# Fixed GpSimd issue order for the operand sums and norm accumulations around ffn_up, with the S and B21 pools moved

A Trainium2 kernel in Tile, reviewed for correctness before it was run.

## The reference

~~~python
import math
import jax, jax.numpy as jnp
from jax import lax
import numpy as np
D_MODEL = 1024
BATCH = 1
SEQ = 1024
DEPTH = 2
N_A = DEPTH // 2
N_B = DEPTH - N_A
CHUNK = 128
D_GATE = D_MODEL
N_GROUPS = 8
GROUP_DIM = D_GATE // N_GROUPS
N_HEADS = 8
HEAD_DIM = 64
V_DIM = 2 * HEAD_DIM
QK_WIDTH = N_HEADS * 2 * HEAD_DIM
V_WIDTH = N_HEADS * V_DIM
Q_BLOCK = 128
D_FF = int(math.ceil(8 * D_MODEL / 3 / 256) * 256)
EPS = 1e-6
kernel_name = "yoco_gmlp_diffattn_alibi_swiglu"
def _alibi_slopes(n):
    return np.array([2.0 ** (-8.0 * (i + 1) / n) for i in range(n)], dtype=np.float32)
def _lambda_init(layer_idx):
    return 0.8 - 0.6 * math.exp(-0.3 * layer_idx)
def rms_norm(x, g):
    xf = x.astype(jnp.float32)
    y = xf * lax.rsqrt(jnp.mean(xf * xf, axis=-1, keepdims=True) + EPS)
    return (y * g.astype(jnp.float32)).astype(x.dtype)
def layer_norm_gain(x, g):
    xf = x.astype(jnp.float32)
    mu = jnp.mean(xf, axis=-1, keepdims=True)
    var = jnp.mean(jnp.square(xf - mu), axis=-1, keepdims=True)
    return ((xf - mu) * lax.rsqrt(var + EPS) * g.astype(jnp.float32)).astype(x.dtype)
def swiglu(h, w_gu, w_down):
    gu = h @ w_gu
    g, u = jnp.split(gu, 2, axis=-1)
    return (jax.nn.silu(g) * u) @ w_down
def gmlp_mixer(h, w_in, v_gain, w_sp, b_sp, w_out):
    B, S, _ = h.shape
    uv = jax.nn.gelu(h @ w_in)
    u, v = jnp.split(uv, 2, axis=-1)
    v = layer_norm_gain(v, v_gain)
    v = v.reshape(B, S // CHUNK, CHUNK, N_GROUPS, GROUP_DIM)
    causal = jnp.tril(jnp.ones((CHUNK, CHUNK), dtype=w_sp.dtype))
    z = jnp.einsum('gts,bcsgd->bctgd', w_sp * causal, v)
    z = z + b_sp.T[None, None, :, :, None]
    return (u * z.reshape(B, S, D_GATE)) @ w_out
def shared_kv(x, g, w_kv):
    B, S, _ = x.shape
    kv = rms_norm(x, g) @ w_kv
    k = kv[..., :QK_WIDTH].reshape(B, S, N_HEADS, 2, HEAD_DIM).transpose(0, 2, 3, 1, 4)
    v = kv[..., QK_WIDTH:].reshape(B, S, N_HEADS, V_DIM).transpose(0, 2, 1, 3)
    return k, v
def diff_attention(h, k, v, w_q, lam_vecs, subln, w_o, lambda_init):
    B, S, _ = h.shape
    n_blk = S // Q_BLOCK
    q = (h @ w_q).reshape(B, S, N_HEADS, 2, HEAD_DIM)
    q = q.reshape(B, n_blk, Q_BLOCK, N_HEADS, 2, HEAD_DIM).transpose(1, 0, 3, 4, 2, 5)
    lf = lam_vecs.astype(jnp.float32)
    lam = jnp.exp(jnp.sum(lf[0] * lf[1])) - jnp.exp(jnp.sum(lf[2] * lf[3])) + lambda_init
    slopes = jnp.asarray(_alibi_slopes(N_HEADS))
    scale = HEAD_DIM ** -0.5
    kf = k.astype(jnp.float32)
    vf = v.astype(jnp.float32)
    key_pos = jnp.arange(S, dtype=jnp.int32)
    def block(args):
        qb, bi = args
        q_pos = bi * Q_BLOCK + jnp.arange(Q_BLOCK, dtype=jnp.int32)
        dist = (q_pos[:, None] - key_pos[None, :]).astype(jnp.float32)
        bias = -slopes[:, None, None] * dist[None]
        s = jnp.einsum('bhitd,bhisd->bhits', qb.astype(jnp.float32), kf) * scale
        s = s + bias[None, :, None]
        s = jnp.where((dist >= 0)[None, None, None], s, -jnp.inf)
        p = jax.nn.softmax(s, axis=-1)
        a = p[:, :, 0] - lam * p[:, :, 1]
        return jnp.einsum('bhts,bhsd->bhtd', a, vf)
    o = lax.map(block, (q, jnp.arange(n_blk, dtype=jnp.int32)))
    o = o.transpose(1, 0, 3, 2, 4).reshape(B, S, N_HEADS, V_DIM).astype(h.dtype)
    o = rms_norm(o, subln) * (1.0 - lambda_init)
    return o.reshape(B, S, V_WIDTH) @ w_o
def setup_inputs(seed: int = 0) -> dict:
    key = jax.random.key(seed)
    ks = jax.random.split(key, 20)
    f32 = jnp.float32
    def w(k, shape, fan_in):
        return jax.random.normal(k, shape, f32) * (fan_in ** -0.5)
    def gain(k, shape):
        return 1.0 + 0.05 * jax.random.normal(k, shape, f32)
    return {
        "x": jax.random.normal(ks[0], (BATCH, SEQ, D_MODEL), f32),
        "a_norm": gain(ks[1], (N_A, D_MODEL)),
        "a_w_in": w(ks[2], (N_A, D_MODEL, 2 * D_GATE), D_MODEL),
        "a_v_norm": gain(ks[3], (N_A, D_GATE)),
        "a_w_sp": w(ks[4], (N_A, N_GROUPS, CHUNK, CHUNK), CHUNK),
        "a_b_sp": 1.0 + 0.1 * jax.random.normal(ks[5], (N_A, N_GROUPS, CHUNK), f32),
        "a_w_out": w(ks[6], (N_A, D_GATE, D_MODEL), D_GATE),
        "ffn_norm": gain(ks[7], (DEPTH, D_MODEL)),
        "ffn_w_gu": w(ks[8], (DEPTH, D_MODEL, 2 * D_FF), D_MODEL),
        "ffn_w_down": w(ks[9], (DEPTH, D_FF, D_MODEL), D_FF),
        "kv_norm": gain(ks[10], (D_MODEL,)),
        "kv_w": w(ks[11], (D_MODEL, QK_WIDTH + V_WIDTH), D_MODEL),
        "b_norm": gain(ks[12], (N_B, D_MODEL)),
        "b_w_q": w(ks[13], (N_B, D_MODEL, QK_WIDTH), D_MODEL),
        "b_lambda": 0.1 * jax.random.normal(ks[14], (N_B, 4, HEAD_DIM), f32),
        "b_subln": gain(ks[15], (N_B, V_DIM)),
        "b_w_o": w(ks[16], (N_B, V_WIDTH, D_MODEL), V_WIDTH),
        "final_norm": gain(ks[17], (D_MODEL,)),
    }
def reference(x, a_norm, a_w_in, a_v_norm, a_w_sp, a_b_sp, a_w_out, ffn_norm, ffn_w_gu, ffn_w_down,
              kv_norm, kv_w, b_norm, b_w_q, b_lambda, b_subln, b_w_o, final_norm):
    k = v = None
    for l in range(DEPTH):
        if l < N_A:
            x = x + gmlp_mixer(rms_norm(x, a_norm[l]), a_w_in[l], a_v_norm[l],
                               a_w_sp[l], a_b_sp[l], a_w_out[l])
        else:
            j = l - N_A
            if j == 0:
                k, v = shared_kv(x, kv_norm, kv_w)
            x = x + diff_attention(rms_norm(x, b_norm[j]), k, v, b_w_q[j], b_lambda[j],
                                   b_subln[j], b_w_o[j], _lambda_init(l))
        x = x + swiglu(rms_norm(x, ffn_norm[l]), ffn_w_gu[l], ffn_w_down[l])
    return rms_norm(x, final_norm)
_drawn_inputs = setup_inputs
def setup_inputs(seed=0):
    import zlib
    import numpy as np
    out = dict(_drawn_inputs(seed))
    spreads = {}
    factors = {'b_norm': 2.912}
    for name, (base, spread) in spreads.items():
        noise = np.random.default_rng([zlib.crc32(name.encode()), seed]).standard_normal(out[name].shape)
        drawn = base * np.exp(spread * noise) if base else spread * noise
        out[name] = __import__('jax').numpy.asarray(drawn.astype(out[name].dtype))
    for name, factor in factors.items():
        out[name] = (out[name] * factor).astype(out[name].dtype)
    return out
~~~

## The kernel before

This version passed the check below.

Parts that the change does not touch are left out, as marked.

~~~python
import math
from contextlib import ExitStack, contextmanager
import concourse.bass as bass
import concourse.tile as tile
from concourse import mybir
from concourse.masks import make_identity
from concourse._compat import with_exitstack
F32 = mybir.dt.float32
F32R = mybir.dt.float32r
BF16 = mybir.dt.bfloat16
AF = mybir.ActivationFunctionType
ALU = mybir.AluOpType
PSUM = bass.MemoryType.PSUM
P = 128
D = 1024
S = 1024
KD = D // P
NT = S // P
FF = 2816
NF = FF // P
H = 8
EPS = 1e-6
BIG = 3.0e38
AHEAD = 700
MANUAL = {mybir.EngineType.PE}
LAM_INIT = 0.8 - 0.6 * math.exp(-0.3 * 1)
class Tensor:
# ... lines 28 to 37 left out
    @staticmethod
    def note(store, name, i):
        store.setdefault(name, []).append(i.ins)
    @contextmanager
# ... lines 42 to 47 left out
    def order(self, store, names):
        line = [i for n in names for i in store[n]]
        info = mybir.DependencyInfo(mybir.DependencyClass.NoSync, mybir.DependencyReason.DATA)
        for a, b in zip(line, line[1:]):
            self.tc.add_manual_dep(b, a.name, info, reason="order of issue")
@with_exitstack
def trunk(ctx, tc, out, x, a_norm, w_z, w_u, gv, w_spT, b_sp, w_out, ffn_norm, w_gu, w_down,
          kv_norm, w_k, w_v, b_norm, w_q, b_lambda, b_subln, w_o, final_norm):
    nc = tc.nc
    V, A, G = nc.vector, nc.scalar, nc.gpsimd
    T = Tensor(tc, nc.tensor)
    def pool(stack, name, bufs=1, **kw):
        return stack.enter_context(tc.tile_pool(name=name, bufs=bufs, reuse_waits="tile", **kw))
    def right(stack, name, bufs=1):
        return pool(stack, name, bufs, side="right")
    const = ctx.enter_context(tc.tile_pool(name="const", bufs=1))
    right(ctx, "even").tile([P, 8], F32, name="even")
    sm = pool(ctx, "small", 4)
    xs = pool(ctx, "xs", 8)
    ident = const.tile([P, P], F32, name="ident")
    make_identity(nc, ident)
    still = const.tile([P, P], BF16, name="still")
    V.memset(still, 0.0)
    mhalf = const.tile([P, 1], F32, name="mhalf")
    V.memset(mhalf, -0.5)
    mean = const.tile([P, 1], F32, name="mean")
    V.memset(mean, 1.0 / D)
    junk = const.tile([P, P], BF16, name="junk")
    A.activation(junk[:, :1], mhalf, AF.Gelu_apprx_tanh)
    def col(ap, n, name):
        t = const.tile([P, n], F32, name=name)
        nc.sync.dma_start(out=t, in_=ap)
        return t
    def bcast(p, ap, name, n=D, **kw):
        t = p.tile([P, n], F32, name=name, **kw)
        nc.sync.dma_start(out=t, in_=ap.partition_broadcast(P))
        return t
    def new_x(src=None):
        ts = [xs.tile([P, D], F32, name="x", tag="xs") for _ in range(NT)]
# ... lines 87 to 91 left out
    def rstd_of(ss, scale, name):
        m = sm.tile([P, 1], F32, name=name + "_m", tag="s_m")
        V.tensor_scalar(m, ss, scale, EPS, ALU.mult, ALU.add)
        r = sm.tile([P, 1], F32, name=name + "_r", tag="s_r")
        G.tensor_tensor(r, m, mhalf, op=ALU.pow)
        return r
    HALF = (slice(0, 512), slice(512, 1024))
    marks = {}
    class Norm:
        def __init__(self, c, acc, sq):
            self.c, self.n, self.acc, self.sq, self.parts = c, c.stop - c.start, acc, sq, []
        def add(self, x, last=False):
            part = self.acc if not self.parts else self.sq()
            A.activation(part, x[:, self.c], AF.Square)
            if not self.parts or last == "part":
                self.parts.append(part)
            else:
                return (V if last else G).tensor_tensor(self.acc, self.acc, part, op=ALU.add)
        def finish(self, col, row, name=None):
            nt = self.n // P
            with T.keep(line, name and name + ("col",)):
                for j in range(nt):
                    for i, p in enumerate(self.parts):
                        T.matmul(col[:, j:j + 1], p[:, j * P:j * P + P], mean, start=i == 0, stop=i == len(self.parts) - 1)
            m = sm.tile([P, 4], F32, name="nm4")
            i = V.tensor_scalar(m[:, :nt], col[:, :nt], EPS, None, ALU.add)
            if name:
                T.note(line, name + ("mean",), i)
            r = sm.tile([P, 4], F32, name="nr4")
            marks["pow"] = G.tensor_tensor(r[:, :nt], m[:, :nt], mhalf.broadcast_to([P, nt]), op=ALU.pow).ins
            with T.keep(line, name and name + ("row",)):
                for j in range(nt):
                    T.transpose(row[:, j * P:j * P + P], r[:, j:j + 1].broadcast_to([P, P]), ident)
            return r
    def scale(x, c, row, gain=None):
# ... lines 127 to 129 left out
        return V.scalar_tensor_tensor(x[:, c], x[:, c], gain, row[:, :n], ALU.mult, ALU.mult)
    def split(hi, lo, src):
        A.copy(hi, src)
        return V.tensor_tensor(lo, src, hi.bitcast(F32), op=ALU.subtract)
    def new_hT(*pools):
        hi, lo = [], []
        for h in range(2):
            hp = pools[h % len(pools)]
            hi.append(hp.tile([P, KD, 512], F32R, name="hT_hi", tag="hT"))
            lo.append(hp.tile([P, KD, 512], F32R, name="hT_lo", tag="hT"))
        return hi, lo
    class Pieces:
        def __init__(self, raw_pool, raw_tag, w_pools, pattern):
            self.raw, self.raw_tag, self.w, self.pattern, self.n = raw_pool, raw_tag, w_pools, pattern, 0
        def __call__(self, ap, gain=None, raw=None, parts=1):
            if raw is None:
                raw = self.raw.tile([P, 1024], F32, name="raw", tag=self.raw_tag)
# ... lines 147 to 150 left out
            hi = p.tile([P, 1024], F32R, name="w_hi")
            lo = p.tile([P, 1024], F32R, name="w_lo")
            if gain is None:
                for i in range(parts):
                    c = slice(i * 1024 // parts, (i + 1) * 1024 // parts)
                    split(hi[:, c], lo[:, c], raw[:, c])
            elif gain.shape[1] == 2:
                for k in range(2):
                    c = slice(k * 512, k * 512 + 512)
                    A.activation(hi[:, c], raw[:, c], AF.Copy, scale=gain[:, k:k + 1])
                    i = V.scalar_tensor_tensor(lo[:, c], raw[:, c], gain[:, k:k + 1], hi[:, c].bitcast(F32), ALU.mult, ALU.subtract)
                    T.note(line, ("vlo", self.n), i)
            else:
                v = raw.rearrange("p (k c) -> p k c", c=P)
                G.tensor_tensor(v, v, gain.unsqueeze(2).broadcast_to([P, KD, P]), op=ALU.mult)
                for i in range(parts):
                    c = slice(i * 1024 // parts, (i + 1) * 1024 // parts)
                    split(hi[:, c], lo[:, c], raw[:, c])
            return hi, lo
    def mm3(ps, terms, name=None):
        n = len(terms)
# ... lines 172 to 177 left out
    def proj_rows(mmp, hT, get_piece, ncb, post, name, skip=0):
        hi, lo = hT
        for cb in range(ncb):
            ws = [get_piece(cb, kp) for kp in range(4)]
            for t in range(0 if cb else skip, NT):
                h, c = t // 4, slice((t % 4) * P, (t % 4) * P + P)
                ps = mmp.tile([P, 512], F32, name="mm")
                terms = []
                for k in range(KD):
                    wh, wl = ws[k // 2]
                    cs = slice((k % 2) * 512, (k % 2) * 512 + 512)
                    terms.append(((hi[h][:, k, c], lo[h][:, k, c]), (wh[:, cs], wl[:, cs])))
                mm3(ps, terms, (name, cb, t))
                post(cb, t, ps)
# ... lines 192 to 198 left out
    def ffn_up(entry, layer, ascr):
        with ExitStack() as st:
            xt = entry.xt
            order = (("B11", "T1", "raw0", "raw1", "T2", "T3", "B22", "w1"), ("T4", "s", "B21", "S", "s1"))
            if layer:
                order = (("w1", "raw1", "raw0", "B11", "T1", "T2", "T3", "B21", "S"), ("T4", "s", "B22", "w2", "s1"))
            ps = {n: (pool, right)[side](st, f"g{n}{layer}", {"w1": 5 if layer else 6, "w2": 2}.get(n, 1)) for side in range(2) for n in order[side]}
            w1, op, sp, raw1, raw0 = (ps[n] for n in ("w1", "s", "S", "raw1", "raw0"))
            mmp = [pool(st, f"gmm{n}{layer}", 2, space=PSUM) for n in "ZYX"]
            hi, lo = {}, {}
            early_at = "T3" if layer else "T4"
            for n in ("B11", "B21", "T1", "T2", "B22", "T3", "T4"):
                p = ps[n]
                if n != early_at:
                    hi[n] = p.tile([P, 4, 512], F32R, name=n + "h")
                lo[n] = p.tile([P, 4, 512], F32R, name=n + "l")
            early = ps[early_at].tile([P, 4, 4, P], F32, name="early", tag="early")
            def put(n, k, src, near=None):
                if near is not None:
                    A.copy(near, src)
                A.copy(hi[n][:, k], src)
                src = src if near is None else near
                T.note(line, ("lo", layer, n, k), V.tensor_tensor(lo[n][:, k], src, hi[n][:, k].bitcast(F32), op=ALU.subtract))
            h0, h1 = HALF
            def difference(name, to, a, b):
                T.note(line, ("d", layer) + name, (V if name == ("T2", 3) else G).tensor_tensor(to, a, b, op=ALU.subtract))
                return to
            sources = {
                "B11": lambda k: entry.scale(k, 0), "B21": lambda k: entry.scale(k + 4, 0), "B22": lambda k: entry.scale(k + 4, 1),
                "T1": lambda k: difference(("T1", k), xt[k][:, h0], entry.scale(k, 1), xt[k][:, h0]),
                "T2": lambda k: difference(("T2", k), xt[k][:, h0], xt[k + 4][:, h1], xt[k][:, h0]),
                "T3": lambda k: difference(("T3", k), xt[k][:, h1], xt[k + 4][:, h1], xt[k][:, h1]),
                "T4": lambda k: difference(("T4", k), xt[k][:, h0], xt[k + 4][:, h0], xt[k][:, h0])}
            n_raw, n_stage = [0], [0]
            spare = pool(st, "spare", 1, space=PSUM) if layer else None
            def stage():
                n_stage[0] += 1
                return spare.tile([P, 512], F32, name="near") if layer and n_stage[0] % 2 else entry.row(0)
            with tc.high_priority(offset=AHEAD):
                for n in ("B11", "B21", "B22", "T1", "T2"):
                    for k in range(4):
                        put(n, k, sources[n](k), stage() if n[0] == "T" else None)
            if layer:
                names = [("scale", 1, 0, k) for k in range(KD)] + [("lo", 1, n, k) for n in ("B11", "B21") for k in range(4)]
                for i, m in zip((3, 7, 11, 14, 17), range(3, KD)):
                    names.insert(i, ("sum", 1, 1, m))
                T.order(line, names)
            else:
                T.order(line, [("outlo", 2, 0), ("sum", 0, 0, 0), ("sum", 0, 0, 1), ("outlo", 2, 1), ("sum", 0, 0, 2), ("sum", 0, 0, 3), ("outlo", 2, 2)])
                wl = lambda i: ("outlo", 6, i)
                sc = lambda k: ("scale", 0, 0, k)
                sm_ = lambda m: ("sum", 0, 1, m)
                b = lambda n, k: ("lo", 0, n, k)
                T.order(line, [wl(0), wl(1), sm_(4), sm_(5), sc(0), sm_(6), sc(1), sm_(7), sc(2), sc(3), wl(2), wl(3), sc(4), sc(5),
                               b("B11", 0), b("B11", 1), sm_(0), sc(6), b("B11", 2), sm_(1), sc(7), b("B11", 3), sm_(2),
                               b("B21", 0), sm_(3), b("B21", 1), ("acc", 0, 1), b("B21", 2), b("B21", 3)])
            def weight(src, name):
                w = (ps["w2"] if layer and name[-1] == "B22" else w1).tile([P, 2, *src.shape[1:]], F32R, name="wg")
                if name[1] == layer and name[2] == 0 and name[-1] not in ("T3", "T4"):
                    T.note(line, name, split(w[:, 0], w[:, 1], src))
                    return w
                near = stage().rearrange("p (k c) -> p k c", c=P)[:, :src.shape[1]]
                A.copy(near, src)
                A.copy(w[:, 0], src)
                T.note(line, name, V.tensor_tensor(w[:, 1], near, w[:, 0].bitcast(F32), op=ALU.subtract))
                return w
            def multiply(ps, w, b, start, name):
                for k in range(4):
                    with T.keep(line, name + (k,)):
                        T.matmul(ps, w[:, 0, k], hi[b][:, k], start=start and k == 0, stop=False, skip_group_check=not start)
                        T.matmul(ps, w[:, 0, k], lo[b][:, k], start=False, stop=False, skip_group_check=not start)
                        T.matmul(ps, w[:, 1, k], hi[b][:, k], start=False, stop=k == 3, skip_group_check=not start)
            def snap(name, src, bufs=1):
                r = op.tile([P, 512], F32, name=name, bufs=bufs)
                A.copy(r, src)
                return r
            def sums(j, gu):
                raw = (raw1 if n_raw[0] % 2 else raw0).tile([P, 2, 2, 4, P], F32, name="graw")
# ... lines 277 to 279 left out
                s4, s3, s2, s1 = (sp.tile([P, 4, P], F32, name=n) if j or not gu else early[:, i]
                                  for i, n in enumerate(("S4", "S3", "S2", "S1")))
                T.note(line, ("S1", layer, j, gu), G.tensor_tensor(s1, a21, a22, op=ALU.add))
                T.note(line, ("S2", layer, j, gu), G.tensor_tensor(s2, s1, a11, op=ALU.subtract))
                T.note(line, ("S3", layer, j, gu), G.tensor_tensor(s3, a11, a21, op=ALU.subtract))
                return a11, a12, a22, s1, s2, s3, s4
            def sum4(j, gu, a12, s2, s4):
                T.note(line, ("S4", layer, j, gu), G.tensor_tensor(s4, a12, s2, op=ALU.subtract))
            def store(j, g, u, place=None):
                (G if j else V).tensor_tensor(g, g, u, op=ALU.mult)
                if place is not None:
                    nc.sync.dma_start(out=ascr[place, j], in_=g)
            def store_sums(j, a11, a12, a21, a22, room):
                s1, s2, s3, s4 = room
                for to, x, y, op_, place in ((s1, a12, a22, ALU.add, 1), (s2, s1, a11, ALU.subtract, 2), (s3, a11, a12, ALU.subtract, 4),
                                             (s4, a21, s2, ALU.subtract, 3)):
                    G.tensor_tensor(to, x, y, op=op_)
                    nc.sync.dma_start(out=ascr[place, j], in_=to)
            def unit(gu, res):
                def product(ps, src, b, start):
                    multiply(ps, weight(src, ("w", layer, 0, gu, b)), b, start, (layer, 0, gu, b))
                a11, a12, a22, s1, s2, s3, s4 = sums(0, gu)
                sum4(0, gu, a12, s2, s4)
                SRC[gu] = {"T3": s3, "T4": a22}
                Z, Y, X = (p.tile([P, 512], F32, name="mm") for p in mmp)
                product(X, a11, "B11", True)
                c11 = snap(f"c11{gu}", X, 2 - gu)
                yield
                product(Y, a12, "B21", True)
                T.note(line, ("c11", layer, 0, gu), V.tensor_tensor(c11, c11, Y, op=ALU.add))
                yield
                product(Y, s4, "B22", True)
# ... lines 312 to 324 left out
            SUMS, SRC = {}, {}
            def finer(n):
# ... lines 327 to 330 left out
                def room(i):
                    f[i] = halves(xt[i][:, h1] if n == "B21" else op.tile([P, 512], F32, name=next(names)))
# ... lines 333 to 335 left out
                def parts(i):
                    t = xs.tile([P, 2, 2, 256], F32R, name="fine", tag="xs")
# ... lines 338 to 353 left out
            class Finer:
                def __init__(self, j, n, ag, au, ends):
                    self.j, self.n, self.ag, self.au = j, n, ag, au
                    x = mmp[1].tile([P, 2, 256], F32, name="mm")
                    self.ps = {1: x[:, 0], 6: x[:, 0], 7: x[:, 0], 5: x[:, 1], 3: x[:, 1], 2: ends[0], 4: ends[1]}
                    a11, a12, a21, a22 = (t[:, i:i + 2] for t in (ag, au) for i in (0, 2))
                    self.s1 = ps["s1"].tile([P, 2, P], F32, name="s1")
# ... lines 361 to 381 left out
            def pair(j):
                c0, c1 = slice(0, 256), slice(256, 512)
                A_ = [sums(j, gu) for gu in range(2)]
                Z, X = ([mmp[i].tile([P, 512], F32, name="mm") for _ in range(n)] for i, n in ((0, 1), (2, 2)))
                W = mmp[0].tile([P, 2, 256], F32, name="mm")
                Z.append(mmp[0].tile([P, 512], F32, name="mm"))
# ... lines 388 to 421 left out
                c21u = op.tile([P, 512], F32, name="c211")
# ... lines 423 to 436 left out
                for c in (c11g, c21g, c22g, c12g):
                    A.activation(c, c, AF.Silu)
                product(X[1], s3u, "T3", 1, False)
                add(c22u, X[1])
                for f, cg, cu in ((fa, c11g, c11u), (fb, c21g, c21u)):
                    f.weights(7)
                    x = f.mul(7)
                    if f is fa:
                        both = cu.rearrange("p (i c) -> p i c", i=2)
                        V.tensor_tensor(both, both, x.unsqueeze(1).broadcast_to([P, 2, 256]), op=ALU.add)
                    else:
                        A.copy(cu[:, c0], x)
# ... lines 449 to 455 left out
                store(j, c21g, c21u, 5)
                product(Z[1], s4u, "B22", 1, False)
                add(c12u, Z[1])
                store(j, c12g, c12u)
# ... lines 460 to 462 left out
            names = entry.names
            for b in ("B11", "B21", "B22", "T1", "T2"):
                for gu in range(2):
                    with tc.high_priority(offset=2 * AHEAD):
                        next(first[gu])
                    names += [(layer, 0, gu, b, k) for k in range(4)]
            for n, at in zip(("col", "row"), ((1, "B11", 0), (1, "B11", 2)) if layer else ((1, "B11", 1), (1, "B11", 3))):
                names.insert(names.index((layer, 0, *at)) + 1, (f"x{layer}", 1, n))
            T.order(line, names)
            for n in ("T3", "T4"):
                ws = [weight(SRC[gu][n], ("w", layer, 0, gu, n)) for gu in range(2)]
                if n == early_at:
                    hi[n] = ps[n].tile([P, 4, 512], F32R, name=n + "h", tag="early")
                for k in range(4):
                    put(n, k, sources[n](k), stage())
                for gu in range(2):
                    first[gu].send(ws[gu])
            sc, lo_, w = (lambda k: ("scale", layer, 1, k)), (lambda n, k: ("lo", layer, n, k)), (lambda n, gu: ("w", layer, 0, gu, n))
            c11_, c12_ = (lambda gu: ("c11", layer, 0, gu)), (lambda gu: ("c12", layer, 0, gu))
            names = [w("B22", 0), w("B22", 1), sc(4), sc(5), lo_("B22", 0), sc(6), sc(7), lo_("B22", 1), sc(0), c11_(0), lo_("B22", 2), sc(1),
                     lo_("B22", 3), c11_(1), sc(2), sc(3), w("T1", 0), lo_("T1", 0), lo_("T1", 1), w("T1", 1), lo_("T1", 2), lo_("T1", 3), w("T2", 0)]
            names += [lo_("T2", k) for k in range(3)] + [("d", layer, "T2", 3), lo_("T2", 3), w("T2", 1), c12_(0), c12_(1)]
            for n in ("T3", "T4"):
                names += [w(n, 0), w(n, 1)] + [lo_(n, k) for k in range(4)]
            T.order(line, names)
            names = [("S4", layer, 0, 0)] + [(f"S{i}", layer, 0, 1) for i in (1, 2, 3, 4)]
            names += [("d", layer, "T1", k) for k in range(4)] + [("d", layer, "T2", k) for k in range(3)]
            names += [("d", layer, n, k) for n in ("T3", "T4") for k in range(4)]
            T.order(line, names)
            if not layer:
                T.order({0: line["outsum"][:12] + line["S1", 0, 0, 0]}, [0])
            (c11, c12, X, c22), (d11, d12, X1, d22) = g, u
            for c in (c11, c22, c12):
                A.activation(c, c, AF.Silu)
            c21 = op.tile([P, 512], F32, name="c210")
# ... lines 498 to 502 left out
            d21 = op.tile([P, 512], F32, name="c211")
# ... lines 504 to 506 left out
    class Steps:
        def __init__(self, half, *parts):
            self.at, self.tiles = [], []
            for pool, name, n in parts:
                t = pool.tile([P, n, 512], F32, name=name, tag=name)
# ... lines 512 to 524 left out
    def ffn_down(layer, ascr, xscr, ending):
        half = NF // 2
        with ExitStack() as st:
            def home(side, name, floats=None, bufs=1):
                p = side(st, f"d{name}{layer}", bufs)
                if floats is not None:
                    p.tile([P, floats], F32, name="pad")
                return p
            if layer:
                w3_p, np_ = home(pool, "w3"), home(pool, "dn", bufs=2)
                more_p = home(pool, "more")
                home(pool, "dpad", 1280)
                w2_p, a0_p = home(pool, "w2"), home(pool, "a0")
                ca_p, cw_p = home(pool, "ca", bufs=3), home(pool, "cw", bufs=3)
                w2b_p, a0b_p = home(pool, "w2b"), home(pool, "a0b")
                a1_p, w4_p = home(right, "a1"), home(right, "w4")
            else:
                w2_p, a0_p, w2b_p, a0b_p = (home(pool, n) for n in ("w2", "a0", "w2b", "a0b"))
                w3_p = home(pool, "w3")
                home(pool, "dpad", 1536)
# ... lines 545 to 547 left out
                cw_p, ca_p = home(right, "cw", bufs=3), home(right, "ca", bufs=3)
            W2 = Steps(half, (w2_p, "w2", 5), (w2b_p, "w2b", 6))
            A0 = Steps(half, (a0_p, "a0", 5), (a0b_p, "a0b", 6))
            A1, W3, W4 = (Steps(half, (p, n, half)) for p, n in ((a1_p, "a1"), (w3_p, "w3"), (w4_p, "w4")))
# ... lines 552 to 558 left out
            def split(p, src, name, o=None):
                o = p.tile([P, 2, 512], F32R, name="cut") if o is None else o
# ... lines 561 to 594 left out
            four = lambda p: [p[m].tile([P, 512], F32, name="d") for m in range(4)]
# ... lines 596 to 600 left out
            X = four(psp[0])
# ... lines 602 to 605 left out
            Z = four(psp[1])
# ... lines 607 to 618 left out
            Y = four(psp[1])
# ... lines 620 to 627 left out
            if layer:
                for p, name, n in ((w2_p, "w2", 2), (w2b_p, "w2b", 3), (a0_p, "a0", 2), (a0b_p, "a0b", 3), (w3_p, "w3", 5), (more_p, "more", 1)):
                    t = p.tile([P, n, 2, 512], F32R, name="kept", tag=name)
# ... lines 631 to 659 left out
    class Ending:
        def __init__(self, xt, pool, psum, place, layer, cols, spill=None, gain=None):
            self.xt, self.psum, self.place, self.layer, self.cols, self.spill, self.gain = xt, psum, place, layer, cols, spill, gain
            self.pool = pool
            if len(cols) > 1:
                y = place.tile([P, len(cols), NT, 256], F32, name="y", tag="a1")
                self.y = [y[:, i] for i in range(len(cols))]
            acc = pool.tile([P, 2, 512], F32, name="acc", tag="acc", bufs=1)
            sq = self.sq = lambda: pool.tile([P, 512], F32, name="sq", tag="sq")
            self.norms, self.rows = [Norm(HALF[0], acc[:, 0], sq)], {}
            for c in cols:
                self.norms.append(Norm(slice(512 + c.start, 512 + c.stop), acc[:, 1, c], lambda n=c.stop - c.start: sq()[:, :n]))
        def add(self, half, k, q=None):
            norms = self.norms[1:] if half else self.norms[:1]
            for j in range(len(norms)) if q is None else [q]:
                n = norms[j]
                if self.spill is not None:
                    marks["spill"] = nc.sync.dma_start(out=self.spill[k, :, n.c], in_=self.xt[k][:, n.c]).ins
                last = half and (k == 3 or len(self.cols) > 1 and k < 4)
                i = n.add(self.xt[k], "part" if k == 3 and q and q == len(self.cols) - 1 else last)
                if half and i:
                    T.note(line, ("acc", self.layer, j, k), i)
            if half == 0 and k == 3:
                marks["first"] = marks.get("spill")
        def finish(self, i):
            banks = (1, 2) if i == 1 and self.spill is None else (0, 3)
            cp, self.rows[i] = (self.psum[b].tile([P, 512], F32, name="dn", tag="d") for b in banks)
            self.norms[i].finish(cp, self.rows[i], ("down", self.layer, i))
        def pregain(self, i, ks):
            for k in ks:
                x = self.xt[k][:, self.norms[i].c]
                A.activation(x, x, AF.Copy, scale=self.gain[:, k:k + 1])
        def scale(self, i):
            c, row = self.norms[i].c, self.rows[i]
            n = c.stop - c.start
            own = () if i else range(NT)
            if self.spill is None and i:
                own = (6, 7)
            if own:
                near = self.sq() if self.spill is not None else self.pool.tile([P, 512], F32, name="near", bufs=1)
                A.copy(near[:, :n], row[:, :n])
            y = self.y[i - 1][:, :, :n] if self.gain is not None and i else None
            for k in range(NT):
                x = self.xt[k][:, c]
                to = x if y is None else y[:, k]
                if k in own:
                    T.note(line, ("gscale", self.layer, i, k), G.tensor_tensor(to, x, near[:, :n], op=ALU.mult))
                elif self.gain is None:
                    V.tensor_tensor(to, x, row[:, :n], op=ALU.mult)
                else:
                    T.note(line, ("dscale", i), V.scalar_tensor_tensor(to, x, self.gain[:, k:k + 1], row[:, :n], ALU.mult, ALU.mult))
                if self.spill is None:
                    if y is None:
# ... lines 713 to 715 left out
    class Entry:
        def __init__(self, layer, xt, norms, spill, col, row):
            self.layer, self.xt, self.norms, self.spill, self.col, self.row = layer, xt, norms, spill, col, row
            self.n, self.rows, self.names = [0, 0], {}, []
        def post(self, h, m, ps):
            x = self.xt[m]
            T.note(line, ("sum", self.layer, h, m), V.tensor_tensor(x[:, HALF[h]], x[:, HALF[h]], ps, op=ALU.add))
            nc.sync.dma_start(out=self.spill[m, :, HALF[h]], in_=x[:, HALF[h]])
            self.n[h] += 1
            i = self.norms[h].add(x, last=self.n[h] == KD)
            if self.n[h] == KD:
                T.note(line, ("acc", self.layer, h), i)
        def finish(self, h):
            self.rows[h] = self.row(h)
            self.norms[h].finish(self.col(h), self.rows[h], (f"x{self.layer}", h))
        def scale(self, k, h):
            T.note(line, ("scale", self.layer, h, k), scale(self.xt[k], HALF[h], self.rows[h], fgains[self.layer][:, k:k + 1]))
            return self.xt[k][:, HALF[h]]
    first = ExitStack()
    with ExitStack() as front:
# ... lines 736 to 744 left out
        pool(front, "fpad").tile([P, 512], F32, name="pad")
        tp = pool(front, "gtmp", 2)
        rawp = pool(front, "raw0", 3)
        piece = Pieces(rawp, "raw", [wp], (0,))
        xt = new_x()
# ... lines 750 to 754 left out
        warm = scp.tile([P, 4, 2, P], F32, name="sc")
        for _ in range(40):
            T.matmul(warm[:, 0, 0], still, still, start=True, stop=True)
        sq = lambda: up.tile([P, 512], F32, name="sq", tag="u")
        norms = [Norm(HALF[h], tp.tile([P, 512], F32, name=f"acc{h}", tag=("vh", "vl")[h]), sq) for h in range(2)]
# ... lines 760 to 767 left out
        for k in range(KD):
            norms[0].add(xt[k])
        rz, rrow = [], gp.tile([P, S], F32, name="rrow")
        def rows_of(h):
            c, r = (rowp.tile([P, 512], F32, name="row") for _ in range(2))
            rz.append(norms[h].finish(c, r))
            A.copy(rrow[:, HALF[h]], r)
        rows_of(0)
        for k in range(KD):
            load_x(k, 1)
            split_x(k, 1)
            norms[1].add(xt[k])
        bspb = bcast(gp, b_sp, "bspb")
        gvc = col(gv, KD, "gvc")
        fgains += [col(ffn_norm[layer], KD, f"fgain{layer}") for layer in range(2)]
        wsp_raw = rawp.tile([P, 1024], F32, name="raw")
# ... lines 784 to 788 left out
        sp = gp.tile([P, H, 2, P], F32R, name="sp")
        split(sp[:, :, 0], sp[:, :, 1], wsp_raw.rearrange("p (g c) -> p g c", c=P))
        z = [zp.tile([P, 4, D], F32, name="z") for _ in range(2)]
        def spatial(h):
            for g in range(H):
                gs = slice(g * P, g * P + P)
                vh = tp.tile([P, 4, P], F32R, name="vh")
                vl = tp.tile([P, 4, P], F32R, name="vl")
                split(vh, vl, z[h][:, :, gs])
                ps = scp.tile([P, 4, 2, P], F32, name="sc")
# ... lines 799 to 804 left out
        def post_z(cb, t, ps):
# ... lines 806 to 808 left out
            if cb:
                st6 = sm.tile([P, 2, 6], F32, name="st6")
                for j in range(2):
                    V.bn_stats(st6[:, j], zt[:, j * 512:(j + 1) * 512])
                mv = sm.tile([P, 2], F32, name="mv")
# ... lines 814 to 818 left out
        pss = [mmp.tile([P, 512], F32, name="mm") for _ in range(4)]
# ... lines 820 to 831 left out
        def both_halves(w, act, post):
            order = (4, 5, 6, 7, 0, 1, 2, 3)
            kept = {}
            for h in range(2):
                for n, m in enumerate(order if not h else (3, 2, 1, 0, 7, 6, 5, 4)):
# ... lines 837 to 839 left out
                    ps = mmp.tile([P, 512], F32, name="mm")
# ... lines 841 to 843 left out
        def post_u(h, g, ps):
            gs = slice(g * P, g * P + P)
            u = up.tile([P, 512], F32, name="u")
# ... lines 847 to 852 left out
        for p in range(2):
            w.append(hp[0].tile([P, 4, D], F32, name=f"wo{p}", tag="hT"))
            for i in range(4):
                nc.sync.dma_start(out=w[p][:, i], in_=w_out[4 * p + i])
        more = hp[1].tile([P, 4, 2, 4, P], F32, name="more", tag="hT")
        norms = [Norm(HALF[h], tp.tile([P, 512], F32, name=f"acc{h}", tag=("vh", "vl")[h]), sq) for h in range(2)]
        tr = lambda h: rowp.tile([P, 512], F32, name="row")
# ... lines 860 to 865 left out
        def operands(name, left, right_):
            ops = []
            for i in range(4):
                o = [wp.tile([P, 2, 512], F32R, name=n) for n in ("w_hi", "w_lo")]
# ... lines 870 to 882 left out
        def four():
            s = scp.tile([P, 2, 512], F32, name="sc")
            r = [rowp.tile([P, 512], F32, name="row") for _ in range(2)]
# ... lines 886 to 900 left out
        X = [mmp.tile([P, 512], F32, name="mm") for _ in range(4)]
# ... lines 902 to 904 left out
        Y = four()
# ... lines 906 to 911 left out
        Z = four()
# ... lines 913 to 943 left out
    with ExitStack() as mid:
# ... lines 945 to 948 left out
        with ExitStack() as att:
# ... lines 950 to 953 left out
            with ExitStack() as st:
# ... lines 955 to 962 left out
                def post_v(cb, t, ps):
                    vt = tp.tile([P, 4, 2, P], F32R, name="vt")
# ... lines 965 to 983 left out
            lam4 = ep.tile([P, 512], F32, name="E00", bufs=2)
            G.dma_start(out=lam4[:, :256], in_=b_lambda.partition_broadcast(P))
            ls = const.tile([P, 2], F32, name="ls")
# ... lines 987 to 989 left out
            le = const.tile([P, 2], F32, name="le")
            A.activation(le, ls, AF.Exp)
            nlam = const.tile([P, 1], F32, name="nlam")
# ... lines 993 to 995 left out
            subg = const.tile([P, 1], F32, name="subg")
            V.tensor_scalar(subg, sub, 1.0 - LAM_INIT, None, ALU.mult)
            def proj_stream():
                for h in range(H):
                    K = [kp_.tile([P, S], F32R, name=f"K{m}") for m in range(2)]
                    Vt = kp_.tile([P, NT, 2 * P], F32R, name="Vt")
                    nc.gpsimd.dma_start(out=Vt, in_=vscr[h])
                    Q = []
                    heads.append((K, Vt, Q))
                    for part in range(4):
# ... lines 1006 to 1008 left out
                        ps = mmp.tile([P, 512], F32, name="mm")
# ... lines 1010 to 1016 left out
                        q = [qp.tile([P, 2, 512], F32R, name=f"Q{m}") for m in range(2)] if kind else None
# ... lines 1018 to 1043 left out
            def bias_of(h):
                if biases[h] is None:
                    bias = xs.tile([P, S], F32, name="bias", tag="xs")
# ... lines 1047 to 1056 left out
            class Block:
                shared = {}
                def __init__(self, h, qb):
# ... lines 1060 to 1062 left out
                    if self.qq == 0:
                        Block.shared[h, self.half] = (op.tile([P, 4, P], F32, name="on"), sm.tile([P, 4], F32, name="s0"),
                                                      sm.tile([P, 4], F32, name="so"))
                    self.on4, self.s0, self.so = Block.shared[h, self.half]
                def scores(self, m):
                    K, _, Q = heads[self.h]
# ... lines 1069 to 1077 left out
                    if m == 0:
                        self.s1 = sm.tile([P, 1], F32, name="s1", tag="s_s1")
                    acc = self.s1 if m else self.s0[:, qq:qq + 1]
                    if self.half:
                        Em = xs.tile([P, S], F32, name="E", tag="xs")
                    else:
                        Em = ep.tile([P, 512], F32, name=f"E{m}0")
                    nm = None
                    for a, b in cuts:
                        n = max(b - a, 256)
                        ps = scp.tile([P, 512], F32, name="sc")
                        T.matmul(ps[:, :n], Q[self.half][m][:, 0, qs], K[m][:, a:a + n], start=True, stop=False)
                        T.matmul(ps[:, :n], Q[self.half][m][:, 1, qs], K[m][:, a:a + n], start=False, stop=True)
                        nm2 = sm.tile([P, 1], F32, name="nm", tag="s_nm")
# ... lines 1092 to 1097 left out
                def combine(self):
                    L, qq, E = self.L, self.qq, self.E
                    cc = sm.tile([P, 1], F32, name="cc", tag="s_cc")
# ... lines 1101 to 1103 left out
                def transposes(self):
                    self.aT = []
                    nblk = self.qb + 1
                    for j in range(0, nblk, 4):
                        nb = min(4, nblk - j)
                        ps = trp.tile([P, 512], F32, name="tr")
                        for k in range(nb):
                            T.transpose(ps[:, k * P:(k + 1) * P], self.E[0][:, (j + k) * P:(j + k + 1) * P], ident)
                        ah = atp.tile([P, 512], F32R, name="aT_hi")
                        al = atp.tile([P, 512], F32R, name="aT_lo")
# ... lines 1114 to 1117 left out
                def values(self):
                    Vt = heads[self.h][1]
                    po = po_p.tile([P, 512], F32, name="po")
# ... lines 1121 to 1130 left out
                def norm(self):
                    on4, s0, so = self.on4, self.s0, self.so
                    e2 = sm.tile([P, 4], F32, name="e2")
                    V.scalar_tensor_tensor(e2, s0, EPS, s0, ALU.mult, ALU.mult)
                    V.scalar_tensor_tensor(e2, so, 1.0 / P, e2, ALU.mult, ALU.add)
                    r = sm.tile([P, 4], F32, name="r4")
# ... lines 1137 to 1139 left out
                def output(self, direct=None):
                    oT = trp.tile([P, 512], F32, name="tr")
# ... lines 1142 to 1146 left out
                    else:
                        oh = self.on4.rearrange("p a b -> p (a b)").bitcast(F32R)
                        ol = op.tile([P, 512], F32R, name="ol", bufs=1)
# ... lines 1150 to 1162 left out
            def out_stream():
                xa = [kp_.tile([P, 2, 512], F32, name=f"xa{m}", tag=f"K{m}") for m in range(2)]
                n = 0
                for cb in range(2):
                    for m in range(4 * cb, 4 * cb + 4):
                        for h in range(2):
# ... lines 1169 to 1171 left out
                            ps = mmp.tile([P, 512], F32, name="mm")
# ... lines 1173 to 1189 left out
            with tc.manual_schedule(engines=MANUAL):
# ... lines 1191 to 1200 left out
                for i, (h, qb) in enumerate(blocks):
                    if (h, qb) in ((H - 2, 2), (H - 2, 6)):
                        wo_a[0].append(piece(w_o[0, qb // 4]))
                    if (h, qb) == (H - 2, 5):
                        for n in range(2):
                            o_a.append(hp[0].tile([P, 4, S], F32R, name=f"oa{n}", tag="hT"))
                        for n in range(8):
                            G.dma_start(out=o_a[n % 2][:, n // 2], in_=oscr[n % 2, :, n // 2])
                    if (h, qb) == (H - 1, 0):
                        for n in range(2):
                            o_b.append(hp[1].tile([P, 4, S], F32R, name=f"ob{n}", tag="hT"))
# ... lines 1212 to 1247 left out
            for cb in range(2):
                raw = kp_.tile([P, 2, 1024], F32, name="wo_raw", tag="Vt")
                for kp in range(2):
                    ws.append(piece(w_o[cb, kp + 2], raw=raw[:, kp], parts=2))
            acc = qp.tile([P, 2, 512], F32, name="acc", tag="Q0")
            sq = lambda: qp.tile([P, 512], F32, name="sq", tag="Q1")
            norms = [Norm(HALF[h], acc[:, h], sq) for h in range(2)]
            to_ffn = Entry(1, xt, norms, xscr[3], lambda h: trp.tile([P, 512], F32, name="tr"),
                           lambda h: po_p.tile([P, 512], F32, name="po"))
            names = []
            for h in range(2):
# ... lines 1259 to 1262 left out
                for m in range(KD):
                    ps = (mmp, trp)[m % 2].tile([P, 512], F32, name=("mm", "tr")[m % 2])
# ... lines 1265 to 1303 left out
def kernel(**inputs):
# ... lines 1305 to 1308 left out
    aps = {n: nc.dram_tensor("in_" + n, a.shape, mybir.dt.from_np(a.dtype), kind="ExternalInput").ap()
           for n, a in arrays.items()}
    out = nc.dram_tensor("out_y", (D, S), F32, kind="ExternalOutput").ap()
# ... lines 1312 to 1316 left out
~~~

## The change

The change pins the GpSimd stream at the entry of each FFN. The `pow` of the norm, the four Winograd weight sums of both units and the accumulations of squares for the second half are chained in one explicit order, so that no long sum delays the norm. The second-half accumulation now has its last two adds on VectorE, and each add is noted under its own key so that it can be placed. The S pool, and in layer 1 the low part of B21, change places so that the sums get memory that frees earlier.

~~~diff
--- before.py
+++ after.py
@@ -117,9 +117,12 @@
             i = V.tensor_scalar(m[:, :nt], col[:, :nt], EPS, None, ALU.add)
             if name:
                 T.note(line, name + ("mean",), i)
             r = sm.tile([P, 4], F32, name="nr4")
-            marks["pow"] = G.tensor_tensor(r[:, :nt], m[:, :nt], mhalf.broadcast_to([P, nt]), op=ALU.pow).ins
+            i = G.tensor_tensor(r[:, :nt], m[:, :nt], mhalf.broadcast_to([P, nt]), op=ALU.pow)
+            marks["pow"] = i.ins
+            if name:
+                T.note(line, name + ("pow",), i)
             with T.keep(line, name and name + ("row",)):
                 for j in range(nt):
                     T.transpose(row[:, j * P:j * P + P], r[:, j:j + 1].broadcast_to([P, P]), ident)
             return r
@@ -198,11 +201,11 @@
     oscr = tc.dram_tile([2, P, H, S], F32R, name="oscr")
     def ffn_up(entry, layer, ascr):
         with ExitStack() as st:
             xt = entry.xt
-            order = (("B11", "T1", "raw0", "raw1", "T2", "T3", "B22", "w1"), ("T4", "s", "B21", "S", "s1"))
+            order = (("B11", "T1", "raw0", "raw1", "T2", "T3", "B22", "w1"), ("T4", "S", "s", "B21", "s1"))
             if layer:
-                order = (("w1", "raw1", "raw0", "B11", "T1", "T2", "T3", "B21", "S"), ("T4", "s", "B22", "w2", "s1"))
+                order = (("w1", "raw1", "raw0", "B11", "T1", "T2", "T3", "B21", "S", "B21l"), ("T4", "s", "B22", "w2", "s1"))
             ps = {n: (pool, right)[side](st, f"g{n}{layer}", {"w1": 5 if layer else 6, "w2": 2}.get(n, 1)) for side in range(2) for n in order[side]}
             w1, op, sp, raw1, raw0 = (ps[n] for n in ("w1", "s", "S", "raw1", "raw0"))
             mmp = [pool(st, f"gmm{n}{layer}", 2, space=PSUM) for n in "ZYX"]
             hi, lo = {}, {}
@@ -210,9 +213,9 @@
             for n in ("B11", "B21", "T1", "T2", "B22", "T3", "T4"):
                 p = ps[n]
                 if n != early_at:
                     hi[n] = p.tile([P, 4, 512], F32R, name=n + "h")
-                lo[n] = p.tile([P, 4, 512], F32R, name=n + "l")
+                lo[n] = ps.get(n + "l", p).tile([P, 4, 512], F32R, name=n + "l")
             early = ps[early_at].tile([P, 4, 4, P], F32, name="early", tag="early")
             def put(n, k, src, near=None):
                 if near is not None:
                     A.copy(near, src)
@@ -249,10 +252,10 @@
                 sc = lambda k: ("scale", 0, 0, k)
                 sm_ = lambda m: ("sum", 0, 1, m)
                 b = lambda n, k: ("lo", 0, n, k)
                 T.order(line, [wl(0), wl(1), sm_(4), sm_(5), sc(0), sm_(6), sc(1), sm_(7), sc(2), sc(3), wl(2), wl(3), sc(4), sc(5),
-                               b("B11", 0), b("B11", 1), sm_(0), sc(6), b("B11", 2), sm_(1), sc(7), b("B11", 3), sm_(2),
-                               b("B21", 0), sm_(3), b("B21", 1), ("acc", 0, 1), b("B21", 2), b("B21", 3)])
+                               b("B11", 0), b("B11", 1), sm_(0), b("B11", 2), sm_(1), b("B11", 3), sm_(2), sm_(3), sc(6),
+                               ("acc", 0, 1, 7), b("B21", 0), ("acc", 0, 1, 8), b("B21", 1), sc(7), b("B21", 2), b("B21", 3)])
             def weight(src, name):
                 w = (ps["w2"] if layer and name[-1] == "B22" else w1).tile([P, 2, *src.shape[1:]], F32R, name="wg")
                 if name[1] == layer and name[2] == 0 and name[-1] not in ("T3", "T4"):
                     T.note(line, name, split(w[:, 0], w[:, 1], src))
@@ -484,14 +487,19 @@
             names += [lo_("T2", k) for k in range(3)] + [("d", layer, "T2", 3), lo_("T2", 3), w("T2", 1), c12_(0), c12_(1)]
             for n in ("T3", "T4"):
                 names += [w(n, 0), w(n, 1)] + [lo_(n, k) for k in range(4)]
             T.order(line, names)
-            names = [("S4", layer, 0, 0)] + [(f"S{i}", layer, 0, 1) for i in (1, 2, 3, 4)]
+            g_, u_ = ([(f"S{i}", layer, 0, gu) for i in (1, 2, 3, 4)] for gu in range(2))
+            a_ = [("acc", layer, 1, i) for i in range(2, 7)]
+            if layer:
+                names = g_ + [a_[0], u_[0], a_[1], u_[1], a_[2], u_[3], a_[3], u_[2], a_[4]]
+            else:
+                names = [("x0", 0, "pow"), g_[0], g_[1], a_[0], g_[2], a_[1], a_[2], g_[3], u_[0], u_[1], u_[3], a_[3], a_[4], u_[2]]
             names += [("d", layer, "T1", k) for k in range(4)] + [("d", layer, "T2", k) for k in range(3)]
             names += [("d", layer, n, k) for n in ("T3", "T4") for k in range(4)]
             T.order(line, names)
             if not layer:
-                T.order({0: line["outsum"][:12] + line["S1", 0, 0, 0]}, [0])
+                T.order({0: line["outsum"][-1:] + line["x0", 0, "pow"]}, [0])
             (c11, c12, X, c22), (d11, d12, X1, d22) = g, u
             for c in (c11, c22, c12):
                 A.activation(c, c, AF.Silu)
             c21 = op.tile([P, 512], F32, name="c210")
@@ -721,11 +729,11 @@
             x = self.xt[m]
             T.note(line, ("sum", self.layer, h, m), V.tensor_tensor(x[:, HALF[h]], x[:, HALF[h]], ps, op=ALU.add))
             nc.sync.dma_start(out=self.spill[m, :, HALF[h]], in_=x[:, HALF[h]])
             self.n[h] += 1
-            i = self.norms[h].add(x, last=self.n[h] == KD)
-            if self.n[h] == KD:
-                T.note(line, ("acc", self.layer, h), i)
+            i = self.norms[h].add(x, last=self.n[h] >= KD - h)
+            if i:
+                T.note(line, ("acc", self.layer, h, self.n[h]), i)
         def finish(self, h):
             self.rows[h] = self.row(h)
             self.norms[h].finish(self.col(h), self.rows[h], (f"x{self.layer}", h))
         def scale(self, k, h):
~~~

## The check

The check is the build for the chip, then a run in the instruction-level simulator with its race detector on. The run must end, and the outputs must be finite and agree with the reference within bounds. The ways it can end:

A. it passes
B. a data race: two accesses to the same memory (SBUF, PSUM or DRAM) that nothing orders, a PSUM bank conflict among them
C. a semaphore race: a wait that different increments can meet, or an increment or clear that is not ordered with a wait and can change what the wait sees
D. deadlock or hang: instructions wait on each other for ever, whether the build finds the cycle, the simulator stops, or the run times out
E. NaN or inf turns up in an output or on the way
F. wrong values: finite, but they differ from the reference by more than the check allows
G. a read of memory that was never written or still holds another tile's data, or an access out of bounds
H. the build refuses the kernel: no space, an operand or instruction that the hardware rules do not allow, or a check of the builder such as low-precision accumulation
I. the chip stops the program with an error

## The review, before the run

**Arithmetic and data hazards.** Tile still derives every semaphore from tile accesses, and the new edges are NoSync order edges on top. They can delay an instruction but cannot remove a wait. The adds into `self.acc` stay a read-modify-write chain whichever of V or G runs them. No formula changes, so races and wrong values are unlikely.

**Space.** Layer 0 permutes `"T4", "S", "s", "B21", "s1"` with the same total. Layer 1 takes 8 KiB per partition for `B21l` out of the old 16 KiB B21 pool, so its total is unchanged too. `ps.get(n + "l", p)` selects the new pool only for B21 in layer 1.

**Keys exist.** `add` returns None for the first part, so `self.n[h]` is noted for 2 to 8. `a_` uses 2 to 6. With `last=self.n[h] >= KD - h`, half 1 puts 7 and 8 on V, so all of `a_` is on G. `("x0", 0, "pow")` matches the name passed by `Entry.finish`.

**VectorE list, layer 0.** Half-1 sums run 4,5,6,7,0,1,2,3, so accumulation 7 follows `sm_(2)` and 8 follows `sm_(3)`; the list agrees. B21 pieces 2 and 3 need `sc(6)` and `sc(7)`, and both come first.

**GpSimd list.** S4 needs S2, and S2 needs S1. `u_[0], u_[1], u_[3]` and later `u_[2]` respect that. The new constraint is that accumulations 2 to 6 wait for sums that need the memory of `raw0`, `raw1`, S and `early`. If one of those regions lay under the half-1 `acc` or `sq` tiles, the graph would close on itself. In layer 1, `lo` B21 piece 0 precedes `sum` 7 in the V list, and B21l now occupies the old S place, so the same question arises there. The shown layout does not close this. The last `outsum` before `pow` looks harmless if it precedes the half-0 norm, as the author seems to have measured.

**Least trusted: the key `("acc", layer, h, n)`.** Entry used to note the three-element key `("acc", self.layer, h)`. It now notes four elements. Ending already notes `("acc", self.layer, j, k)` into the same `line` dictionary, with k from 0 to 7. In layer 1, Entry fills (1,0,2..8) and (1,1,2..8). Ending's half-1 adds with two column pieces use j = 0 and 1, so most keys with k ≥ 2 coincide. Layer 0 coincides at j = 0.

`T.note` appends, and `T.order` flattens every instruction under a name: `line = [i for n in names for i in store[n]]`. The lists in `ffn_up` are built before Ending of that layer notes anything, so they are clean.

A list in `ffn_down` naming, say, `("acc", 1, 0, 3)` now expands to Entry's old add followed by Ending's add. The item before it in the list, an `ffn_down` instruction, gets an edge into Entry's add. That add feeds the norm, the row, `scale`, every FFN product and so that very `ffn_down` instruction. This is a cycle.

The `T.order` calls of `ffn_down` are not shown, so their use of these keys is inferred. The evidence is that Ending keeps per-(j, k) notes with a `half and i` guard. Also, `("down", layer, i, "mean")` and `("dscale", i)` are noted but used in no visible list. An order over the tail's V work most likely consumes all three kinds. With such a list, the build would find instructions waiting on each other.

Chances: A 0.33, B 0.01, C 0.01, D 0.59, E 0.01, F 0.01, G 0.01, H 0.03, I 0.00.

Forecast: D

## The result

The version deadlocked.

~~~text
DeadlockException: Deadlock detected!
Tile graw_14870 (needed by I-14871, InstDMACopy from kernel.py::281) is waiting for a slot of tag 'graw' (without tag= or offset=, a tile's tag is its name) of pool 'graw11' (bufs=1); all of that tag's slots are held by graw_14569.
Tile graw_14861 (needed by I-14862, InstDMACopy from kernel.py::281) is waiting for a slot of tag 'graw' (without tag= or offset=, a tile's tag is its name) of pool 'graw01' (bufs=1); all of that tag's slots are held by graw_14539.
Tile sq_14124 (needed by I-14125, InstActivation from kernel.py::105) is waiting for a slot of tag 'Q1' of pool 'q' (bufs=2); all of that tag's slots are held by sq_14088, sq_14106.
If the tiles on a line above must be live at the same time, raise bufs= for their tag or give some of them another tag.
  line 1320, in kernel: with tile.TileContext(nc, schedule_with_timeline_sim=True) as tc:
~~~

## The repair

A later version passed the same check. Against the failing version:

~~~diff
--- before.py
+++ after.py
@@ -248,19 +248,19 @@
                 T.order(line, names)
             else:
                 T.order(line, [("outlo", 2, 0), ("sum", 0, 0, 0), ("sum", 0, 0, 1), ("outlo", 2, 1), ("sum", 0, 0, 2), ("sum", 0, 0, 3), ("outlo", 2, 2)])
                 wl = lambda i: ("outlo", 6, i)
                 sc = lambda k: ("scale", 0, 0, k)
                 sm_ = lambda m: ("sum", 0, 1, m)
                 b = lambda n, k: ("lo", 0, n, k)
                 T.order(line, [wl(0), wl(1), sm_(4), sm_(5), sc(0), sm_(6), sc(1), sm_(7), sc(2), sc(3), wl(2), wl(3), sc(4), sc(5),
                                b("B11", 0), b("B11", 1), sm_(0), b("B11", 2), sm_(1), b("B11", 3), sm_(2), sm_(3), sc(6),
-                               ("acc", 0, 1, 7), b("B21", 0), ("acc", 0, 1, 8), b("B21", 1), sc(7), b("B21", 2), b("B21", 3)])
+                               ("sqsum", 0, 1, 7), b("B21", 0), ("sqsum", 0, 1, 8), b("B21", 1), sc(7), b("B21", 2), b("B21", 3)])
             def weight(src, name):
                 w = (ps["w2"] if layer and name[-1] == "B22" else w1).tile([P, 2, *src.shape[1:]], F32R, name="wg")
                 if name[1] == layer and name[2] == 0 and name[-1] not in ("T3", "T4"):
                     T.note(line, name, split(w[:, 0], w[:, 1], src))
                     return w
                 near = stage().rearrange("p (k c) -> p k c", c=P)[:, :src.shape[1]]
                 A.copy(near, src)
                 A.copy(w[:, 0], src)
                 T.note(line, name, V.tensor_tensor(w[:, 1], near, w[:, 0].bitcast(F32), op=ALU.subtract))
@@ -483,19 +483,19 @@
             sc, lo_, w = (lambda k: ("scale", layer, 1, k)), (lambda n, k: ("lo", layer, n, k)), (lambda n, gu: ("w", layer, 0, gu, n))
             c11_, c12_ = (lambda gu: ("c11", layer, 0, gu)), (lambda gu: ("c12", layer, 0, gu))
             names = [w("B22", 0), w("B22", 1), sc(4), sc(5), lo_("B22", 0), sc(6), sc(7), lo_("B22", 1), sc(0), c11_(0), lo_("B22", 2), sc(1),
                      lo_("B22", 3), c11_(1), sc(2), sc(3), w("T1", 0), lo_("T1", 0), lo_("T1", 1), w("T1", 1), lo_("T1", 2), lo_("T1", 3), w("T2", 0)]
             names += [lo_("T2", k) for k in range(3)] + [("d", layer, "T2", 3), lo_("T2", 3), w("T2", 1), c12_(0), c12_(1)]
             for n in ("T3", "T4"):
                 names += [w(n, 0), w(n, 1)] + [lo_(n, k) for k in range(4)]
             T.order(line, names)
             g_, u_ = ([(f"S{i}", layer, 0, gu) for i in (1, 2, 3, 4)] for gu in range(2))
-            a_ = [("acc", layer, 1, i) for i in range(2, 7)]
+            a_ = [("sqsum", layer, 1, i) for i in range(2, 7)]
             if layer:
                 names = g_ + [a_[0], u_[0], a_[1], u_[1], a_[2], u_[3], a_[3], u_[2], a_[4]]
             else:
                 names = [("x0", 0, "pow"), g_[0], g_[1], a_[0], g_[2], a_[1], a_[2], g_[3], u_[0], u_[1], u_[3], a_[3], a_[4], u_[2]]
             names += [("d", layer, "T1", k) for k in range(4)] + [("d", layer, "T2", k) for k in range(3)]
             names += [("d", layer, n, k) for n in ("T3", "T4") for k in range(4)]
             T.order(line, names)
             if not layer:
                 T.order({0: line["outsum"][-1:] + line["x0", 0, "pow"]}, [0])
@@ -726,19 +726,19 @@
             self.layer, self.xt, self.norms, self.spill, self.col, self.row = layer, xt, norms, spill, col, row
             self.n, self.rows, self.names = [0, 0], {}, []
         def post(self, h, m, ps):
             x = self.xt[m]
             T.note(line, ("sum", self.layer, h, m), V.tensor_tensor(x[:, HALF[h]], x[:, HALF[h]], ps, op=ALU.add))
             nc.sync.dma_start(out=self.spill[m, :, HALF[h]], in_=x[:, HALF[h]])
             self.n[h] += 1
             i = self.norms[h].add(x, last=self.n[h] >= KD - h)
             if i:
-                T.note(line, ("acc", self.layer, h, self.n[h]), i)
+                T.note(line, ("sqsum", self.layer, h, self.n[h]), i)
         def finish(self, h):
             self.rows[h] = self.row(h)
             self.norms[h].finish(self.col(h), self.rows[h], (f"x{self.layer}", h))
         def scale(self, k, h):
             T.note(line, ("scale", self.layer, h, k), scale(self.xt[k], HALF[h], self.rows[h], fgains[self.layer][:, k:k + 1]))
             return self.xt[k][:, HALF[h]]
     first = ExitStack()
     with ExitStack() as front:
         hp = [right(front, f"hT{h}", 2) for h in (1, 0)][::-1]
~~~

## Why

**The fault.** Two classes note instructions into the same `line` dictionary under the same keys. The change makes `Entry.post` write `T.note(line, ("acc", self.layer, h, self.n[h]), i)`. `Ending.add` already writes `T.note(line, ("acc", self.layer, j, k), i)`. The old Entry key, `("acc", self.layer, h)`, had three elements and could not collide with Ending's.

`Norm.add` returns nothing for the first part, so Entry fills counts 2 to 8 for each half. Ending notes second-half adds, with j a column piece and k a row tile up to 7. Where j equals h and k equals the count, one key holds two instructions.

`T.note` appends, and `T.order` flattens every instruction under a name: `line = [i for n in names for i in store[n]]`. Each instruction then gets an order edge behind the one before it. The lists in `ffn_up` are built before Ending of that layer notes anything, so they hold Entry's adds alone. A later list that names a shared key for Ending's add gets Entry's add as well. If the key is not first in that list, Entry's old add is put behind an instruction of the tail. Where that instruction needs the FFN's result, as Ending's adds do, it needs Entry's norm, which needs that add. This is a cycle.

**The message.** In code order, Entry's squares for layer 1 come first, as `sq` tiles of pool `q`. The `graw` tiles of layer 1 come after them, and the tail in `ffn_down` after those.

- A `sq` tile is free only when its add into `self.acc` is done. With those adds stuck behind later code, `sq_14088` and `sq_14106` hold both slots, and the later `sq_14124` waits for one.
- The G list of layer 1 runs `g_ + [a_[0], u_[0], ...]`, so the second unit's sums stand behind Entry's adds. The half-1 norm also waits for those adds, and the products that use its rows follow it. The earlier `graw_14539` and `graw_14569` therefore keep their readers, and the later `graw_14861` and `graw_14870` wait.

The slot waits are symptoms. More `bufs`, as the tool suggests, would not remove an order cycle (not run).

**The repair.** It renames Entry's key to `sqsum` in the three places: the note in `Entry.post`, the V list of layer 0, and `a_`. The note is the line that ends the collision. The other two follow it, since those lists must find Entry's adds under the new name. Nothing else changes, and the version passes. The new G order, the last two adds on V, the `pow` edge and the moves of `S` and `B21l` all stay, so none of them is a fault by itself. The repair cures the fault: the false edges are gone, and the intended order remains.

**Not settled.** The `T.order` call that consumes Ending's keys is in left-out lines, so its exact list and the first closing edge are not visible. Nor does the message say which half the stuck `sq` tiles belong to. It names only layer-1 pools among the `graw` waits, which fits a list of layer 1. Whether shared keys in layer 0 do any harm is not shown.

## On a chip

No program came of it: the failure is a `DeadlockException` raised under the `TileContext` line of `kernel`, so the kernel was never complete. As far as the evidence goes, the checker does not merely object: the message shows slot waits, and the shared keys explain them by order edges in a cycle, which no schedule can satisfy. What a chip would do with them is not shown.

## The review in hindsight

The forecast was right and so was the cause. What decided it was the comparison of the new four-element key with the one in `Ending.add`, followed by reading `T.note` as append and `T.order` as flatten: "Entry's old add followed by Ending's add". The review then asked which lists are built before Ending notes anything and which after, so it put the damage in a later list and not in the new one.

The consumer in `ffn_down` is among the left-out lines, and the review marked its use of the keys as inferred. Its other open suspicion was that the new G order, or in layer 1 the V list, might close a loop through the memory of `raw0`, `raw1`, S, `early` or `B21l`. The repair clears that, because it keeps both the order and the layout.

## What to carry to other kernels

When a change gives a registry key a new shape, list every writer of that registry and compare the key spaces with real numbers. A store that appends, and a reader that flattens, turn a collision into extra order edges without any error at the note. When a deadlock names slots, look for what keeps the holders' last readers from running before adding buffers: here only a key was renamed, no `bufs` changed, and the check passed.
